# A change to a kernel

A Trainium2 kernel in Tile. Each change is traced through the code before it is run; then its result is given, and at the end why.

## The inputs

From the reference program:

~~~python
D_MODEL = 1024
BATCH = 1
SEQ = 1024
DEPTH = 1
DILATED_PATTERNS = ((128, 1), (512, 4), (2048, 16))
N_GROUPS = len(DILATED_PATTERNS)
HEADS_PER_GROUP = 4
N_HEADS_A = N_GROUPS * HEADS_PER_GROUP
HEAD_DIM = 128
QKV_WIDTH = N_HEADS_A * HEAD_DIM
ATTN_OUT = HEADS_PER_GROUP * HEAD_DIM
CONV_DIM = D_MODEL
CONV_WIDTH = 31
D_FF = 2816
FFN_CONV_WIDTH = 3
N_BUCKETS = 32
MAX_DISTANCE = 2048
IN_WIDTH = 3 * QKV_WIDTH + 2 * CONV_DIM + 2 * D_MODEL
RMS_EPS = 1e-6
LN_EPS = 1e-5
NEG_INF = -1e30
kernel_name = "hybrid_dilated_attn_conformer_convffn"
_drawn_inputs = setup_inputs
def setup_inputs(seed: int = 0) -> dict:
    key = jax.random.key(seed)
    ks = jax.random.split(key, 24)
    f32 = jnp.float32
    nrm = lambda k, shape, scale: jax.random.normal(k, shape, f32) * scale
    gain = lambda k, shape: 1.0 + 0.05 * jax.random.normal(k, shape, f32)
    return {
        "x": jax.random.normal(ks[0], (BATCH, SEQ, D_MODEL), f32),
        "w_in": nrm(ks[1], (DEPTH, D_MODEL, IN_WIDTH), D_MODEL ** -0.5),
        "b_gate": nrm(ks[2], (DEPTH, 2 * D_MODEL), 0.02),
        "rel_bias": nrm(ks[3], (N_BUCKETS, N_HEADS_A), 0.5),
        "w_attn_out": nrm(ks[4], (DEPTH, ATTN_OUT, D_MODEL), ATTN_OUT ** -0.5),
        "conv_dw_w": nrm(ks[5], (DEPTH, CONV_WIDTH, CONV_DIM), CONV_WIDTH ** -0.5),
        "conv_dw_b": nrm(ks[6], (DEPTH, CONV_DIM), 0.02),
        "conv_ln_g": gain(ks[7], (DEPTH, CONV_DIM)),
        "conv_ln_b": nrm(ks[8], (DEPTH, CONV_DIM), 0.02),
        "conv_pw_w": nrm(ks[9], (DEPTH, CONV_DIM, D_MODEL), CONV_DIM ** -0.5),
        "w_out": nrm(ks[10], (DEPTH, D_MODEL, D_MODEL), D_MODEL ** -0.5),
        "norm_mix_pre": gain(ks[11], (DEPTH, D_MODEL)),
        "norm_mix_post": gain(ks[12], (DEPTH, D_MODEL)),
        "norm_ffn_pre": gain(ks[13], (DEPTH, D_MODEL)),
        "norm_ffn_post": gain(ks[14], (DEPTH, D_MODEL)),
        "w_up": nrm(ks[15], (DEPTH, D_MODEL, 2 * D_FF), D_MODEL ** -0.5),
        "ffn_conv_w": nrm(ks[16], (DEPTH, FFN_CONV_WIDTH, 2 * D_FF), FFN_CONV_WIDTH ** -0.5),
        "ffn_conv_b": nrm(ks[17], (DEPTH, 2 * D_FF), 0.02),
        "w_down": nrm(ks[18], (DEPTH, D_FF, D_MODEL), D_FF ** -0.5),
    }
def setup_inputs(seed=0):
    import zlib
    import numpy as np
    out = dict(_drawn_inputs(seed))
    spreads = {}
    factors = {'b_gate': 8.0, 'conv_ln_b': 3.492, 'ffn_conv_b': 3.476}
    for name, (base, spread) in spreads.items():
        noise = np.random.default_rng([zlib.crc32(name.encode()), seed]).standard_normal(out[name].shape)
        drawn = base * np.exp(spread * noise) if base else spread * noise
        out[name] = __import__('jax').numpy.asarray(drawn.astype(out[name].dtype))
    for name, factor in factors.items():
        out[name] = (out[name] * factor).astype(out[name].dtype)
    return out
~~~

## The kernel

This version passes the check below. Parts that the changes do not touch are left out, as marked.

~~~python
import math
from contextlib import ExitStack
import numpy as np
import concourse.bass as bass
import concourse.tile as tile
from concourse import mybir
from concourse.masks import make_identity
from concourse._compat import with_exitstack
F32 = mybir.dt.float32
F32R = mybir.dt.float32r
I32 = mybir.dt.int32
AF = mybir.ActivationFunctionType
ALU = mybir.AluOpType
AX = mybir.AxisListType
P = 128
S = 1024
D = 1024
KC = D // P
NT = S // P
NH = 4
HD = 128
DFF = 2816
NF = DFF // P
TAPS = 31
RMS_EPS = 1e-6
# ... lines 26 to 32 left out
BCOLS = 1024
# ... lines 34 to 39 left out
    sel = np.zeros((33, BCOLS), np.float32)
    sel[32] = MASK
# ... lines 42 to 57 left out
        first = n == 0 if g == 0 else n % 2 == 0 if g == 1 else True
# ... lines 59 to 64 left out
def trunk_kernel(ctx: ExitStack, tc: tile.TileContext, a, out):
    nc = tc.nc
    PSUM = bass.MemoryType.PSUM
    const = ctx.enter_context(tc.tile_pool(name="const", bufs=1))
    wpool = ctx.enter_context(tc.tile_pool(name="wpool", bufs=1))
    dpool = ctx.enter_context(tc.tile_pool(name="dpool", bufs=32))
    psum = ctx.enter_context(tc.tile_pool(name="psum", bufs=1, space=PSUM))
    dram = ctx.enter_context(tc.tile_pool(name="dram", bufs=1, space=bass.MemoryType.DRAM))
    def pp_tile():
        return psum.tile([P, S], F32, tag="pp", name="pp", bufs=2)
    banks = [0]
    def ps_tile(shape=(P, 512), tag=None):
        if tag is None:
            tag = ("ps", "pt", "ps", "po")[banks[0] % 4]
            banks[0] += 1
        return psum.tile(list(shape), F32, tag=tag, name=tag, bufs=2 if tag == "ps" else 1)
    n_tiles = [0]
    def dt(dtype=F32, shape=(P, S)):
        n_tiles[0] += 1
        return dpool.tile(list(shape), dtype, tag="d", name=f"d{n_tiles[0]}", uniquify=True)
    def f(ap):
        return ap.bitcast(F32)
    ident = const.tile([P, P], F32, name="ident")
    make_identity(nc, ident)
    mix_g = const.tile([P, KC], F32, name="mix_g")
    ffn_g = const.tile([P, KC], F32, name="ffn_g")
    conv_w = const.tile([P, KC, TAPS], F32, name="conv_w")
    conv_b = const.tile([P, KC], F32, name="conv_b")
    gate_b = const.tile([P, 2 * KC], F32, name="gate_b")
# ... lines 94 to 105 stand in the diff
        t = pool.tile([P, n], F32, tag=f"{tag}t", name=f"{tag}t", bufs=2)
        nc.vector.tensor_scalar(h, ss, scale, eps, op0=ALU.mult, op1=ALU.add)
        nc.vector.tensor_scalar(t.bitcast(I32), h.bitcast(I32), 1, None, op0=ALU.logical_shift_right)
        nc.vector.tensor_scalar(y.bitcast(I32), t.bitcast(I32), -1.0, float(0x5F3759DF - (1 << 31)),
                                op0=ALU.mult, op1=ALU.add)
        nc.vector.tensor_scalar(h, h, 0.5, None, op0=ALU.mult)
        for _ in range(3):
            if n == 1:
                nc.vector.scalar_tensor_tensor(t, y, h, y, op0=ALU.mult, op1=ALU.mult)
            else:
                nc.vector.tensor_mul(t, y, y)
                nc.vector.tensor_mul(t, t, h)
            nc.vector.scalar_tensor_tensor(y, t, 1.5, y, op0=ALU.subtract, op1=ALU.mult)
        return y
    def transposed(rows, parts, gain, tag=None):
        n = len(rows)
        for k in range(KC):
            pt = ps_tile((P, n, P), tag)
            for t in range(n):
                nc.tensor.transpose(pt[:, t, :], rows[t][:, k * P:(k + 1) * P], ident)
            pt = pt.rearrange("p a b -> p (a b)")
            hi, lo = parts(k)
            nc.scalar.activation(hi, pt, AF.Copy, scale=gain[:, k:k + 1])
            nc.vector.scalar_tensor_tensor(lo, pt, gain[:, k:k + 1], f(hi), op0=ALU.mult, op1=ALU.subtract)
    def split(raw, shape, pool, tag, bufs):
        hi = pool.tile(list(shape), F32R, tag=f"{tag}h", name=f"{tag}h", bufs=bufs)
        lo = pool.tile(list(shape), F32R, tag=f"{tag}l", name=f"{tag}l", bufs=bufs)
        nc.scalar.copy(hi, raw)
        nc.vector.tensor_sub(lo, raw, f(hi))
        return hi, lo
    def load_pair(src, groups):
        res = []
        for g in range(groups):
            raw = wpool.tile([P, 2, 256], F32, tag="wr", name="wr", bufs=3)
            nc.sync.dma_start(raw, src[g])
            res.append(split(raw, (P, 2, 256), wpool, "w", 7))
        return res
    def load_v(g, k):
        raw = wpool.tile([P, NH * HD], F32, tag="wr", name="wr", bufs=3)
        nc.sync.dma_start(raw, a["w_v"][g, k])
        return split(raw, (P, NH * HD), wpool, "w", 7)
    def mm3(ps, lh, ll, rh, rl, first, last):
        nc.tensor.matmul(ps, lh, rh, start=first, stop=False)
        nc.tensor.matmul(ps, lh, rl, start=False, stop=False)
        nc.tensor.matmul(ps, ll, rh, start=False, stop=last)
    def project(w, c, x, ps, halves=(0, 1)):
        nk = 2 * len(w)
        cs = slice(c * P, c * P + P)
        for h in halves:
            for k in range(nk):
# ... lines 156 to 243 stand in the diff
                r = 4 if g == 1 else 8
                return ap.rearrange("p (i r) -> p r i", r=r)
            def blocks(ap, g):
                if g == 0:
                    return ap
                r = 4 if g == 1 else 8
                return ap.rearrange("p (r i) -> p r i", r=r)
            def values_of(g):
                vt = [dt(F32R, (P, NH, 2, HD)) for _ in range(NT)]
                st = 1 if g == 0 else 4 if g == 1 else 8
# ... lines 254 to 260 stand in the diff
                            ps = pv[t4 // 2][:, (t4 % 2) * 512:(t4 % 2) * 512 + 512]
                            sl = slice(o, o + (P - 1) * st + 1, st)
                            nc.tensor.matmul(ps, hTh[k][:, sl], wh, start=k == 0, stop=False)
                            nc.tensor.matmul(ps, hTh[k][:, sl], wl, start=False, stop=False)
                            nc.tensor.matmul(ps, hTl[k][:, sl], wh, start=False, stop=k == KC - 1)
                    for t4 in range(4):
                        src = pv[t4 // 2][:, (t4 % 2) * 512:(t4 % 2) * 512 + 512].rearrange("p (j c) -> p j c", c=HD)
                        dst = vt[half * 4 + t4]
                        nc.scalar.copy(dst[:, :, 0, :], src)
                        nc.vector.tensor_sub(dst[:, :, 1, :], src, f(dst[:, :, 0, :]))
                return vt
            def head(g, j, vt, n_out):
                bt = att.tile([P, 256], F32, tag="bias", name="bias", bufs=2)
# ... lines 274 to 280 left out
                qh, ql, kh, kl = (dt(F32R) for _ in range(4))
# ... lines 282 to 291 left out
            def core(g, j, bt, qk, vt):
# ... lines 293 to 298 left out
                    ps = ps_tile((P, 2, 256), "ps")
# ... lines 300 to 319 left out
                    pt = ps_tile((P, 4, P), "pt")
# ... lines 321 to 326 left out
                    po = ps_tile((P, 2, 2 * HD), "po")
# ... lines 328 to 339 left out
                def spill():
                    for scr, src in ((oscr, ost), (mscr, ml)):
# ... lines 342 to 344 left out
                        elif g == 1:
                            dst = scr.rearrange("(n q r) g j e -> q r n g j e", n=2, r=4)
                            for r in range(4):
                                nc.gpsimd.dma_start(dst[:, r, :, g, j, :], src[:, 2 * r:2 * r + 2, :])
                        else:
                            dst = scr.rearrange("(q b) g j e -> q b g j e", b=8)[:, :, g, j, :]
                            nc.gpsimd.dma_start(dst, src)
                ps = [scores(st) for st in steps[:2]]
                pe = softmax(steps[0], ps[0])
                for i, st in enumerate(steps):
                    if i + 2 < len(steps):
                        ps.append(scores(steps[i + 2]))
# ... lines 357 to 382 stand in the diff
            nc.scalar.dma_start(ln_g, a["ln_g"])
            nc.scalar.dma_start(ln_b, a["ln_b"])
            def nat_tile():
                return mid.tile([P, S], F32, tag="nat", name="nat", bufs=5)
            mls = mid.tile([P, NT, 3, NH, 2], F32, name="mls")
            beta = mid.tile([P, NT, 3, NH], F32, name="beta")
            wsum = mid.tile([P, NT, NH], F32, name="wsum")
# ... lines 390 to 405 left out
            def merge(n):
                if not aTh:
                    aTh.extend(dt(F32R) for _ in range(NH))
                    aTl.extend(dt(F32R) for _ in range(NH))
                ld = mid.tile([P, 3, NH, HD], F32, tag="ld", name="ld", bufs=2)
                nc.sync.dma_start(ld, oscr[n * P:(n + 1) * P])
                for g in range(3):
                    nc.vector.tensor_mul(ld[:, g], ld[:, g], beta[:, n, g].unsqueeze(2).to_broadcast((P, NH, HD)))
                nc.vector.tensor_add(ld[:, 0], ld[:, 0], ld[:, 1])
                nc.vector.tensor_add(ld[:, 0], ld[:, 0], ld[:, 2])
                pt = ps_tile((P, 4, P))
                for j in range(NH):
                    nc.tensor.transpose(pt[:, j, :], ld[:, 0, j, :], ident)
                cs = slice(n * P, (n + 1) * P)
                for j in range(NH):
# ... lines 421 to 431 stand in the diff
                for t in range(4 * h, 4 * h + 4):
                    x = nat_tile()
                    nc.sync.dma_start(x, convn[t * P:(t + 1) * P, :])
                    st = mid.tile([P, 2, 6], F32, tag="st", name="st", bufs=2)
# ... lines 436 to 439 left out
                    r = rsqrt_of(mv[:, 1:2], 1.0, LN_EPS, mid, "ln")
                    nc.vector.tensor_scalar(x, x, mv[:, 0:1], r, op0=ALU.subtract, op1=ALU.mult)
                    nat.append(x)
                for k in range(KC):
                    pt = ps_tile((P, 4, P))
# ... lines 445 to 447 left out
                    nc.scalar.activation(s, pt.rearrange("p a b -> p (a b)"), AF.Silu,
                                         scale=ln_g[:, k:k + 1], bias=ln_b[:, k:k + 1])
# ... lines 450 to 481 left out
        h2T, X = {}, {}
        tok = ctx.enter_context(tc.tile_pool(name="tok", bufs=1))
        def u_tile():
            return tok.tile([P, S], F32, tag="u", name="u", bufs=6)
        with tc.tile_pool(name="res", bufs=1) as res:
# ... lines 487 to 491 left out
                    raw = wpool.tile([P, 512], F32, tag="wr", name="wr", bufs=3)
# ... lines 493 to 502 left out
            for h in range(2):
                h2 = []
                for t in range(4):
# ... lines 506 to 515 left out
                    ss = res.tile([P, 4], F32, tag="ss", name="ss", bufs=2)
                    cols = [slice(q * 512, q * 512 + 512) for q in range(2)]
                    if T < NT - 1:
# ... lines 519 to 521 left out
                        po = oc
# ... lines 523 to 526 left out
                    for q, cs in enumerate(cols):
                        nc.vector.scalar_tensor_tensor(y[:, cs], po[:, cs], r, post[:, cs], op0=ALU.mult, op1=ALU.mult)
                        nc.vector.tensor_add(xr[:, cs], y[:, cs], xr[:, cs])
                        nc.scalar.activation(y[:, cs], xr[:, cs], AF.Square, accum_out=ss[:, 2 + q:3 + q])
                    nc.gpsimd.dma_start(x2s[T * P:(T + 1) * P, :], xr)
                    nc.vector.tensor_add(ss[:, 2:3], ss[:, 2:3], ss[:, 3:4])
                    r2 = rsqrt_of(ss[:, 2:3], 1.0 / D, RMS_EPS, res, "rp")
                    nc.vector.tensor_scalar(y, xr, r2, None, op0=ALU.mult)
                    h2.append(y)
                if h == 0:
                    for k in range(KC):
                        h2T[k] = dt(F32R, (P, 2, 512))
                    transposed(h2, lambda k: (h2T[k][:, 0], h2T[k][:, 1]), ffn_g)
        def parts(x):
# ... lines 541 to 550 stand in the diff
                c = k + 4 * n
                for t in range(4):
                    nc.tensor.transpose(pt[:, t, :], h2[t][:, c * P:c * P + P], ident)
                x = wide[k][:, n * 512:(n + 1) * 512]
                nc.scalar.activation(x, pt.rearrange("p a b -> p (a b)"), AF.Copy, scale=ffn_g[:, c:c + 1])
                X[("B12", "B22")[n], k] = parts(x)
        b12 = [w[:, 0:512] for w in wide]
        b22 = [w[:, 512:1024] for w in wide]
        ts = [u_tile() for _ in range(2)]
        ts = [ts[k // 2][:, (k % 2) * 512:(k % 2) * 512 + 512] for k in range(4)]
        for k in range(4):
            nc.vector.tensor_sub(ts[k], b12[k], f(h2T[k][:, 0]))
# ... lines 563 to 574 left out
    with tc.tile_pool(name="ffn", bufs=1) as ffn:
        fscr = dram.tile([NF, P, S], F32, name="fscr")
        uscr = dram.tile([2, 2, P, S], F32, name="uscr")
        def scaled(src, c):
            o = u_tile()
            nc.scalar.activation(o, src, AF.Identity, scale=ffn_w[:, c, 2:3], bias=ffn_b[:, c:c + 1])
            return o
        def taps(o, src, c):
            for k in (1, 0):
                d = 2 - k
                nc.vector.scalar_tensor_tensor(o[:, d:], src[:, :S - d], ffn_w[:, c, k:k + 1], o[:, d:],
                                               op0=ALU.mult, op1=ALU.add)
        def raw_tile(early=False):
            if early:
# ... lines 589 to 606 stand in the diff
            for h in range(2):
                for n, j in enumerate(js):
                    if n == 0:
                        both = pp_tile()
                        pss = [both[:, 0:512], both[:, 512:1024]]
                    else:
                        pss = [ps_tile(tag=tag) for tag in (("ps", "ps"), ("pt", "po"))[h]]
                    for c, ps in enumerate(pss):
                        for kh in range(2):
                            key = j, 2 * c + kh
                            if h == 0 or key not in kept:
                                w = wsplit(quadrant(*key))
                                if len(kept) < 7:
# ... lines 620 to 626 stand in the diff
                for c in range(2):
                    nc.gpsimd.dma_start(uscr[j, c], us[j, c])
        def plain_out(j):
            o = []
            for c in range(2):
                u = u_tile()
                nc.gpsimd.dma_start(u, uscr[j, c])
                o.append(scaled(u, c * NF + j))
                taps(o[c], u, c * NF + j)
# ... lines 636 to 678 stand in the diff
                self.ov = scaled(self.val, NF + self.j)
            def taps_gate(self):
                taps(self.og, self.gate, self.j)
            def gelu(self):
                nc.scalar.activation(self.og, self.og, AF.Gelu_apprx_tanh)
            def taps_val(self):
                taps(self.ov, self.val, NF + self.j)
            def join(self):
# ... lines 687 to 709 stand in the diff
        def finish(T, banks):
            xr = u_tile()
            nc.sync.dma_start(xr, x2s[T * P:(T + 1) * P, :])
            o = u_tile()
            nc.scalar.copy(o[:, cols[0]], banks[0])
            nc.vector.tensor_copy(o[:, cols[1]], banks[1])
            ss = ffn.tile([P, 2], F32, tag="ss", name="ss", bufs=2)
            for q, cs in enumerate(cols):
                sq = ffn.tile([P, 512], F32, tag="ws", name="sq", bufs=4)
                nc.scalar.activation(sq, o[:, cs], AF.Square, accum_out=ss[:, q:q + 1])
                nc.vector.tensor_mul(o[:, cs], o[:, cs], post[:, cs])
# ... lines 721 to 725 left out
        def down(h, late=3):
            wide = [pp_tile() for _ in range(2)]
            banks = [[w[:, cs] for cs in cols] for w in wide]
            banks += [[ps_tile(tag="ps") for _ in range(2)], [ps_tile(tag=tag) for tag in ("pt", "po")]]
            def load(k):
                ft = dt(F32R, (P, 2, 512))
                nc.gpsimd.dma_start(f(ft[:, 1]), fscr[k][:, h * 512:(h + 1) * 512])
                nc.scalar.copy(ft[:, 0], f(ft[:, 1]))
                nc.vector.tensor_sub(ft[:, 1], f(ft[:, 1]), f(ft[:, 0]))
                w = []
                for cs in cols:
                    raw = raw_tile()
                    nc.sync.dma_start(raw, a["w_down"][k * P:(k + 1) * P, cs])
                    w.append(wsplit(raw))
                return ft, w
# ... lines 741 to 758 left out
def _pairs(w, cols):
    K, N = w.shape
    blk = w.reshape(K // 256, 2, P, N // P, P)
    out = []
    for c0, c1 in cols:
        out.append(np.stack([blk[:, :, :, c0], blk[:, :, :, c1]], axis=3).transpose(0, 2, 1, 3, 4))
    return np.ascontiguousarray(np.stack(out).reshape(len(cols), K // 256, P, 2, 256))
def _quads(w, cols):
    blk = w.reshape(2, 4, P, w.shape[1] // P, P)
    out = [blk[:, :, :, c].transpose(0, 2, 1, 3).reshape(2, P, 512) for pair in cols for c in pair]
    return np.ascontiguousarray(np.stack(out).reshape(len(cols), 4, P, 512))
_OUT = ((1, S, D), "float32")
def _layout(i):
    w_in = i["w_in"][0]
    b = {"v": 24, "c_val": 36, "c_gate": 44, "g_a": 52, "g_c": 60}
    def vec(v):
        return np.ascontiguousarray(v.reshape(-1, P).T)
    two = [(2 * m, 2 * m + 1) for m in range(4)]
    return {
        "x": i["x"][0],
# ... lines 779 to 788 stand in the diff
        "w_up": _quads(i["w_up"][0], [(j, NF + j) for j in range(NF)]),
        "w_down": i["w_down"][0],
        "gate_b": vec(i["b_gate"][0]),
        "conv_w": np.ascontiguousarray(i["conv_dw_w"][0].reshape(TAPS, KC, P).transpose(2, 1, 0)),
        "conv_b": vec(i["conv_dw_b"][0]), "ln_g": vec(i["conv_ln_g"][0]), "ln_b": vec(i["conv_ln_b"][0]),
        "ffn_w": np.ascontiguousarray(i["ffn_conv_w"][0].reshape(3, 2 * NF, P).transpose(2, 1, 0)),
        "ffn_b": vec(i["ffn_conv_b"][0]),
    }
def kernel(**inputs):
    import concourse.bacc as bacc
    from concourse.bass_utils import run_bass_kernel_spmd
# ... lines 800 to 810 left out
~~~

## The check

Each version is built for the chip and then run in the instruction-level simulator with its race detector on. The run must end, and the outputs must be finite and agree with the reference within bounds. A version can fail by a data race, a semaphore race, a deadlock, NaN or inf, wrong values, a read of memory that it has not written, or a refusal by the build. The simulator fills memory that was never written with NaN and refuses most reads of bytes that still belong to an earlier tile. Tile gives a tile its slot at its first write; tiles of one tag take their slots in the order in which the code first writes them, while other ready work may be reordered; a deadlock over slots is found when the kernel is built.

## Change 1, to the kernel above

~~~diff
--- before.py
+++ after.py
@@ -94,12 +94,12 @@
     ffn_w = const.tile([P, 2 * NF, 3], F32, name="ffn_w")
     ffn_b = const.tile([P, 2 * NF], F32, name="ffn_b")
     def small_loads():
-        nc.scalar.dma_start(ffn_g, a["ffn_g"])
-        nc.scalar.dma_start(conv_w, a["conv_w"])
-        nc.scalar.dma_start(conv_b, a["conv_b"])
-        nc.scalar.dma_start(gate_b, a["gate_b"])
-        nc.scalar.dma_start(ffn_w, a["ffn_w"])
-        nc.scalar.dma_start(ffn_b, a["ffn_b"])
+        nc.gpsimd.dma_start(ffn_g, a["ffn_g"])
+        nc.gpsimd.dma_start(conv_w, a["conv_w"])
+        nc.gpsimd.dma_start(conv_b, a["conv_b"])
+        nc.gpsimd.dma_start(gate_b, a["gate_b"])
+        nc.gpsimd.dma_start(ffn_w, a["ffn_w"])
+        nc.gpsimd.dma_start(ffn_b, a["ffn_b"])
     def rsqrt_of(ss, scale, eps, pool, tag, n=1):
         h = pool.tile([P, n], F32, tag=f"{tag}h", name=f"{tag}h", bufs=2)
         y = pool.tile([P, n], F32, tag=f"{tag}y", name=f"{tag}y", bufs=2)
@@ -156,88 +156,266 @@
                 wh, wl = w[k // 2]
                 xh, xl = x(k, h)
                 mm3(ps[:, h * 512:h * 512 + 512], wh[:, k % 2, cs], wl[:, k % 2, cs], xh, xl, k == 0, k == nk - 1)
+    def wsplit(raw):
+        return split(raw, (P, 512), wpool, "w", 7)
+    WEIGHT = {"P1": "a11", "P2": "a12", "P3": "s4", "P4": "a22", "P5": "s1", "P6": "s2", "P7": "s3"}
+    OPERAND = {"P1": "B11", "P2": "B21", "P3": "B22", "P4": "T4", "P5": "T1", "P6": "T2", "P7": "T3"}
+    AT = {"P1": 2, "P5": 4, "P2": 7, "P6": 8, "P7": 10, "P3": 12, "P4": 13}
+    RAWS = ("a11", "a12", "a21", "a22")
+    AHEAD = 5
+    LO, HI = slice(0, 512), slice(512, 1024)
+    def product(ps, w, X, x, first, last, open_=False):
+        for k in range(4):
+            cs = slice(k * P, k * P + P)
+            xh, xl = X[x, k]
+            for n, (wp, xp) in enumerate(((w[0], xh), (w[0], xl), (w[1], xh))):
+                nc.tensor.matmul(ps, wp[:, cs], xp, start=first and k == 0 and n == 0,
+                                 stop=last and k == 3 and n == 2, skip_group_check=open_)
+    class Seven:
+        raws = {}
+        def __init__(self, src, X, j):
+            self.src, self.X, self.j = src, X, j
+            self.t = {}
+        def load(self, name, q):
+            self.t[name] = self.raws[name]()
+            nc.sync.dma_start(self.t[name], self.src[q])
+        def sum_(self, name, op, a, b):
+            self.t[name] = self.sum_tile()
+            getattr(nc.gpsimd, op)(self.t[name], self.t[a], self.t[b])
+        def split(self, p):
+            self.t[p] = wsplit(self.t[WEIGHT[p]])
+        def multiply(self, p):
+            if p == "P1":
+                self.b1, self.b2 = [ps_tile(tag=tag) for tag in (("ps", "ps"), ("pt", "po"))[self.n % 2]]
+            b = self.b1 if p in ("P1", "P2", "P3") else self.b2
+            product(b, self.t[p], self.X, OPERAND[p], p in ("P1", "P5"), False, True)
+        def take(self, p):
+            if p == "P5":
+                self.gate = self.out_tile()
+                nc.scalar.copy(self.gate[:, HI], self.b2)
+                nc.scalar.copy(self.b2, self.b1)
+            elif p == "P2":
+                nc.scalar.copy(self.gate[:, LO], self.b1)
+            elif p == "P6":
+                nc.scalar.copy(self.b1, self.b2)
+            elif p == "P7":
+                self.val = self.out_tile()
+                nc.vector.tensor_add(self.val[:, HI], self.b2, self.gate[:, HI])
+            elif p == "P3":
+                nc.vector.tensor_add(self.gate[:, HI], self.b1, self.gate[:, HI])
+            elif p == "P4":
+                nc.scalar.copy(self.val[:, LO], self.b2)
+        def steps(self):
+            yield from ((AT[p], 0, lambda p=p: self.multiply(p)) for p in AT)
+            yield from ((AT[p] - AHEAD, 2, lambda p=p: self.split(p)) for p in AT)
+            yield from ((AT[p], 5, lambda p=p: self.take(p)) for p in AT)
+            for at, name, q in ((-5, "a21", 2), (-5, "a22", 3), (-5, "a11", 0), (0, "a12", 1), (5, "a22", 3)):
+                yield at, 1, lambda name=name, q=q: self.load(name, q)
+            for at, *args in ((-3, "s1", "tensor_add", "a21", "a22"), (-2, "s3", "tensor_sub", "a11", "a21"),
+                              (-1, "s2", "tensor_sub", "s1", "a11"), (3, "s4", "tensor_sub", "a12", "s2")):
+                yield at, 3, lambda args=args: self.sum_(*args)
+            for at, what in self.after():
+                yield at, 4, what
+    def weave(pairs, sum_tile, extra=()):
+        todo = list((at, rank, -1, what) for at, rank, what in extra)
+        for n, pair in enumerate(pairs):
+            pair.n, pair.sum_tile = n, sum_tile
+            todo += [(7 * n + at, rank, n, what) for at, rank, what in pair.steps()]
+        with tc.manual_schedule():
+            for *_, what in sorted(todo, key=lambda x: x[:3]):
+                what()
     with ExitStack() as mix:
         hTh, hTl = [], []
         def full(xh, xl):
             return lambda k, h: (xh[k][:, h * 512:h * 512 + 512], xl[k][:, h * 512:h * 512 + 512])
         h_in = full(hTh, hTl)
-        with tc.tile_pool(name="xs", bufs=1) as xs:
-            xt = [dt() for _ in range(NT)]
-            for i in range(NT):
-                nc.sync.dma_start(xt[i], a["x"][i * P:(i + 1) * P, :])
-            nc.scalar.dma_start(mix_g, a["mix_g"])
-            hTh += [dt(F32R) for _ in range(KC)]
-            hTl += [dt(F32R) for _ in range(KC)]
-            first_w = None
-            for T0, n in ((0, 1), (1, 3), (4, 4)):
-                rows = xt[T0:T0 + n]
-                ss = xs.tile([P, 4], F32, tag="ss", name="ss", bufs=2)
-                for t in range(n):
-                    sq = xs.tile([P, D], F32, tag="sq", name="sq", bufs=2)
-                    nc.scalar.activation(sq, rows[t], AF.Square, accum_out=ss[:, t:t + 1])
-                r = rsqrt_of(ss[:, :n], 1.0 / D, RMS_EPS, xs, f"rx{n}", n)
-                for t in range(n):
-                    if n == 4 and t == 3:
-                        nc.scalar.mul(rows[t], rows[t], r[:, t:t + 1])
-                    else:
-                        nc.vector.tensor_scalar(rows[t], rows[t], r[:, t:t + 1], None, op0=ALU.mult)
-                ts = slice(T0 * P, (T0 + n) * P)
-                transposed(rows, lambda k: (hTh[k][:, ts], hTl[k][:, ts]), mix_g)
-                if not first_w:
-                    first_w = [load_v(0, k) for k in range(4)]
-            small_loads()
         convn = dram.tile([S, D], F32, name="convn")
         oscr = dram.tile([S, 3, NH, HD], F32, name="oscr")
         mscr = dram.tile([S, 3, NH, 2], F32, name="mscr")
         sigc = dram.tile([KC, P, S], F32, name="sigc")
         vscr = dram.tile([12, BCOLS], F32, name="vscr")
         bscr = dram.tile([12, P, BW[0]], F32, name="bscr")
+        cinscr = dram.tile([KC, P, S], F32, name="cinscr")
+        def conv_taps(m, cin, acc):
+            yield lambda: nc.vector.tensor_scalar(acc, cin[:, 0:S], conv_w[:, m, 0:1], conv_b[:, m:m + 1],
+                                                  op0=ALU.mult, op1=ALU.add)
+            for k in range(1, TAPS):
+                yield lambda k=k: nc.vector.scalar_tensor_tensor(acc, cin[:, k:k + S], conv_w[:, m, k:k + 1], acc,
+                                                                 op0=ALU.mult, op1=ALU.add)
+        def conv_half(nat, acc, q, tag=None):
+            pt = ps_tile((P, 4, P), "pt") if tag is None else pp_tile()[:, 0:512].rearrange("p (a b) -> p a b", b=P)
+            for k in range(4):
+                nc.tensor.transpose(pt[:, k, :], acc[:, (4 * q + k) * P:(4 * q + k + 1) * P], ident)
+            nc.scalar.copy(nat[:, q * 512:(q + 1) * 512], pt.rearrange("p a b -> p (a b)"))
+        def conv_store(m, nat):
+            nc.gpsimd.dma_start(
+                convn.rearrange("(n p) (m c) -> p n m c", p=P, c=P)[:, :, m, :],
+                nat[:, 0:S].rearrange("p (n c) -> p n c", c=P))
+        with tc.tile_pool(name="pre", bufs=1) as pre:
+            def raw_tile():
+                return pre.tile([P, 512], F32, tag="wq", name="wq", bufs=2)
+            def early_tile():
+                return wpool.tile([P, 512], F32, tag="wr", name="wr", bufs=3)
+            def u_tile():
+                return pre.tile([P, S], F32, tag="u", name="u", bufs=4)
+            def cin_tile():
+                return pre.tile([P, TAPS - 1 + S], F32, tag="cin", name="cin", bufs=2)
+            xt = [dt() for _ in range(NT)]
+            for i in range(4):
+                nc.sync.dma_start(xt[i], a["x"][i * P:(i + 1) * P, :])
+            nc.scalar.dma_start(mix_g, a["mix_g"])
+            small_loads()
+            hTh += [dt(F32R) for _ in range(KC)]
+            hTl += [dt(F32R) for _ in range(KC)]
+            def norm_rows(T0, n):
+                rows = xt[T0:T0 + n]
+                ss = pre.tile([P, 4], F32, tag="ss", name="ss", bufs=2)
+                for t in range(n):
+                    sq = dt()
+                    nc.scalar.activation(sq, rows[t], AF.Square, accum_out=ss[:, t:t + 1])
+                r = rsqrt_of(ss[:, :n], 1.0 / D, RMS_EPS, pre, f"rx{n}", n)
+                for t in range(n):
+                    if n == 4 and t >= 2:
+                        nc.scalar.mul(rows[t], rows[t], r[:, t:t + 1])
+                    else:
+                        nc.vector.tensor_scalar(rows[t], rows[t], r[:, t:t + 1], None, op0=ALU.mult)
+                return rows
+            for T0, n in ((0, 1), (1, 3)):
+                ts = slice(T0 * P, (T0 + n) * P)
+                transposed(norm_rows(T0, n), lambda k: (hTh[k][:, ts], hTl[k][:, ts]), mix_g)
+            X = {}
+            for k in range(KC):
+                for b, h in (("B11", LO), ("B12", HI)) if k < 4 else (("B21", LO), ("B22", HI)):
+                    X[b, k % 4] = (hTh[k][:, h], hTl[k][:, h])
+            cins = [cin_tile() for _ in range(2)]
+            kept = {}
+            def glu_plain(h):
+                for j in range(2):
+                    if j == 0:
+                        both = pp_tile()
+                        pss = [both[:, LO], both[:, HI]]
+                    else:
+                        pss = [ps_tile(tag=tag) for tag in (("ps", "ps"), ("pt", "po"))[h]]
+                    for c, ps in enumerate(pss):
+                        for kh in range(2):
+                            key = j, 2 * c + kh
+                            if h == 0 or key not in kept:
+                                raw = early_tile()
+                                nc.sync.dma_start(raw, a["w_glu"][key])
+                                w = wsplit(raw)
+                                if len(kept) < 6:
+                                    kept[key] = w
+                            else:
+                                w = kept[key]
+                            product(ps, w, X, ("B11", "B21", "B12", "B22")[2 * h + kh], kh == 0, kh == 1)
+                    cs = slice(TAPS - 1 + h * 512, TAPS - 1 + (h + 1) * 512)
+                    nc.scalar.activation(cins[j][:, cs], pss[0], AF.Sigmoid)
+                    nc.vector.tensor_mul(cins[j][:, cs], pss[1], cins[j][:, cs])
+            for cin in cins:
+                nc.gpsimd.memset(cin[:, 0:TAPS - 1], 0.0)
+            glu_plain(0)
+            for i in range(4, 8):
+                nc.sync.dma_start(xt[i], a["x"][i * P:(i + 1) * P, :])
+            rows = norm_rows(4, 4)
+            def parts(x, hi, lo):
+                nc.scalar.copy(hi, x)
+                nc.vector.tensor_sub(lo, x, f(hi))
+            wide = [u_tile() for _ in range(4)]
+            for k in range(4):
+                for n, tag in enumerate(("pt", "po")):
+                    pt = ps_tile((P, 4, P), tag)
+                    c = k + 4 * n
+                    for t in range(4):
+                        nc.tensor.transpose(pt[:, t, :], rows[t][:, c * P:c * P + P], ident)
+                    x = wide[k][:, n * 512:(n + 1) * 512]
+                    nc.scalar.activation(x, pt.rearrange("p a b -> p (a b)"), AF.Copy, scale=mix_g[:, c:c + 1])
+                    parts(x, hTh[c][:, HI], hTl[c][:, HI])
+            def operand(name, k, x):
+                t = dt(F32R, (P, 2, 512))
+                parts(x, t[:, 0], t[:, 1])
+                X[name, k] = (t[:, 0], t[:, 1])
+            b12 = [w[:, LO] for w in wide]
+            b22 = [w[:, HI] for w in wide]
+            sums = [dt() for _ in range(2)]
+            sums = [sums[k // 2][:, (LO, HI)[k % 2]] for k in range(4)]
+            for k in range(4):
+                nc.vector.tensor_sub(sums[k], b12[k], f(X["B11", k][0]))
+                nc.vector.tensor_sub(sums[k], sums[k], f(X["B11", k][1]))
+                operand("T1", k, sums[k])
+            for k in range(4):
+                nc.vector.tensor_sub(sums[k], b22[k], sums[k])
+                operand("T2", k, sums[k])
+            for k in range(4):
+                nc.gpsimd.tensor_sub(b12[k], b22[k], b12[k])
+                operand("T3", k, b12[k])
+            for k in range(4):
+                nc.vector.tensor_sub(sums[k], f(X["B21", k][0]), sums[k])
+                nc.vector.tensor_add(sums[k], sums[k], f(X["B21", k][1]))
+                operand("T4", k, sums[k])
+            glu_plain(1)
+            class Mix(Seven):
+                raws = {"a11": raw_tile, "a12": raw_tile, "a21": early_tile, "a22": early_tile}
+                out_tile = staticmethod(u_tile)
+            class Glu(Mix):
+                def after(self):
+                    g = lambda: self.gate
+                    return ((13, lambda: nc.scalar.activation(g(), g(), AF.Sigmoid)),
+                            (14, lambda: nc.vector.tensor_mul(g(), g(), self.val)),
+                            (15, lambda: nc.gpsimd.dma_start(cinscr[self.j], g())))
+            class Gates(Mix):
+                def open_(self, x, m):
+                    nc.scalar.activation(x, x, AF.Sigmoid, bias=gate_b[:, KC + m:KC + m + 1])
+                def after(self):
+                    m = 2 * self.j
+                    return ((13, lambda: self.open_(self.gate, m)),
+                            (14, lambda: nc.gpsimd.dma_start(sigc[m], self.gate)),
+                            (14, lambda: self.open_(self.val, m + 1)),
+                            (15, lambda: nc.gpsimd.dma_start(sigc[m + 1], self.val)))
+            extra = []
+            acc = [None]
+            def conv_start():
+                acc[0] = pre.tile([P, S], F32, tag="acc", name="acc", bufs=1)
+            for m, at in ((0, 3), (1, 40)):
+                cin = cins[m]
+                extra.append((at, 0, conv_start))
+                for i in range(TAPS):
+                    extra.append((at + i, 4.5, lambda m=m, cin=cin, i=i: list(conv_taps(m, cin, acc[0]))[i]()))
+                for q in range(2):
+                    extra.append((at + TAPS + 1 + q, -1, lambda cin=cin, q=q: conv_half(cin, acc[0], q, "pp")))
+                extra.append((at + TAPS + 4, 4.5, lambda m=m, cin=cin: conv_store(m, cin)))
+            weave([Glu(a["w_glu"][m], X, m) for m in range(2, KC)] + [Gates(a["w_gc"][m], X, m) for m in range(4)],
+                  lambda: pre.tile([P, 512], F32, tag="ws", name="ws", bufs=4), extra)
         with tc.tile_pool(name="att", bufs=1) as att:
             relb = att.tile([33, 12], F32, name="relb")
             sel = att.tile([33, BCOLS], F32, tag="cin", name="sel", bufs=2)
             vrow = att.tile([12, BCOLS], F32, tag="cin", name="vrow", bufs=2)
             nc.vector.memset(relb[32:33, :], 1.0)
-            nc.scalar.dma_start(relb[0:32, :], a["rel_bias"])
-            nc.scalar.dma_start(sel, a["sel"])
+            nc.gpsimd.dma_start(relb[0:32, :], a["rel_bias"])
+            nc.gpsimd.dma_start(sel, a["sel"])
             for h in range(2):
                 pv = ps_tile()
                 nc.tensor.matmul(pv[:12, :], relb, sel[:, h * 512:(h + 1) * 512], start=True, stop=True)
                 nc.vector.tensor_copy(vrow[:, h * 512:(h + 1) * 512], pv[:12, :])
-            nc.scalar.dma_start(vscr, vrow)
+            nc.gpsimd.dma_start(vscr, vrow)
             for g in range(3):
-                nc.scalar.dma_start(
+                nc.gpsimd.dma_start(
                     bscr[4 * g:4 * g + 4, :, :BW[g]],
                     vscr[4 * g:4 * g + 4, BOFF[g]:BOFF[g] + BW[g]].unsqueeze(1).to_broadcast((4, P, BW[g])))
             ready = []
-            def conv(m, cin):
+            def conv(m):
+                cin = att.tile([P, TAPS - 1 + S], F32, tag="cin", name="cin", bufs=2)
                 acc = att.tile([P, S], F32, tag="acc", name="acc", bufs=2)
+                nc.gpsimd.memset(cin[:, 0:TAPS - 1], 0.0)
+                nc.gpsimd.dma_start(cin[:, TAPS - 1:], cinscr[m])
                 with tc.high_priority(offset=-LAG):
-                    nc.vector.tensor_scalar(acc, cin[:, 0:S], conv_w[:, m, 0:1], conv_b[:, m:m + 1],
-                                            op0=ALU.mult, op1=ALU.add)
-                    for k in range(1, TAPS):
-                        nc.vector.scalar_tensor_tensor(acc, cin[:, k:k + S], conv_w[:, m, k:k + 1], acc,
-                                                       op0=ALU.mult, op1=ALU.add)
+                    for tap in conv_taps(m, cin, acc):
+                        tap()
                 ready.append((m, cin, acc))
             def conv_out():
                 m, nat, acc = ready.pop(0)
                 for q in range(2):
-                    pt = ps_tile((P, 4, P), "pt")
-                    for k in range(4):
-                        nc.tensor.transpose(pt[:, k, :], acc[:, (4 * q + k) * P:(4 * q + k + 1) * P], ident)
-                    nc.scalar.copy(nat[:, q * 512:(q + 1) * 512], pt.rearrange("p a b -> p (a b)"))
-                nc.gpsimd.dma_start(
-                    convn.rearrange("(n p) (m c) -> p n m c", p=P, c=P)[:, :, m, :],
-                    nat[:, 0:S].rearrange("p (n c) -> p n c", c=P))
-            def glu(m):
-                w = load_pair(a["w_glu"][m], 4)
-                pv, pg = pp_tile(), pp_tile()
-                cin = att.tile([P, TAPS - 1 + S], F32, tag="cin", name="cin", bufs=2)
-                project(w, 1, h_in, pg)
-                nc.scalar.activation(cin[:, TAPS - 1:], pg, AF.Sigmoid)
-                project(w, 0, h_in, pv)
-                nc.vector.memset(cin[:, 0:TAPS - 1], 0.0)
-                nc.vector.tensor_mul(cin[:, TAPS - 1:], pv, cin[:, TAPS - 1:])
-                conv(m, cin)
+                    conv_half(nat, acc, q)
+                conv_store(m, nat)
             def perm(ap, g):
                 if g == 0:
                     return ap
@@ -254,7 +432,7 @@
                 for half in range(2):
                     pv = [pp_tile() for _ in range(2)]
                     for k in range(KC):
-                        wh, wl = first_w[k] if (g, half) == (0, 0) and k < 4 else load_v(g, k)
+                        wh, wl = load_v(g, k)
                         for t4 in range(4):
                             T = half * 4 + t4
                             o = T * P if g == 0 else (T % 2) * 512 + T // 2 if g == 1 else T
@@ -357,26 +535,26 @@
                     nxt = softmax(steps[i + 1], ps[i + 1]) if i + 1 < len(steps) else None
                     values(st, pe)
                     pe = nxt
-            glus = {(0, 0): [0], (0, 1): [1], (0, 3): [2], (1, 1): [3], (1, 3): [4], (2, 1): [5], (2, 3): [6, 7]}
+            convs = {(0, 0): [2], (0, 2): [3], (1, 0): [4], (1, 2): [5], (2, 0): [6], (2, 2): [7]}
             for g in range(3):
                 vt = values_of(g)
                 for j in range(NH):
-                    head(g, j, vt, 0 if j % 2 == 0 else len(ready) if (g, j) == (2, 3) else min(len(ready), 1))
-                    for m in glus.get((g, j), ()):
-                        glu(m)
-            def gates(mp, which, sink):
-                w = load_pair(a["w_gate"][which * 4 + mp], 4)
+                    head(g, j, vt, j % 2 if (g, j) != (2, 3) else 0)
+                    for m in convs.get((g, j), ()):
+                        conv(m)
+            ga = {}
+            def gates(mp):
+                w = load_pair(a["w_gate"][mp], 4)
                 for c in range(2):
                     m = 2 * mp + c
                     pg = pp_tile()
                     project(w, c, h_in, pg)
-                    sg = dt()
-                    nc.scalar.activation(sg, pg, AF.Sigmoid, bias=gate_b[:, which * KC + m:which * KC + m + 1])
-                    sink(m, sg)
-            for mp in range(4):
-                gates(mp, 1, lambda m, sg: nc.sync.dma_start(sigc[m], sg))
-                if mp % 2:
-                    conv_out()
+                    ga[m] = dt()
+                    nc.scalar.activation(ga[m], pg, AF.Sigmoid, bias=gate_b[:, m:m + 1])
+            for mp in range(2):
+                gates(mp)
+            while ready:
+                conv_out()
         with tc.tile_pool(name="mid", bufs=1) as mid:
             ln_g = mid.tile([P, KC], F32, name="ln_g")
             ln_b = mid.tile([P, KC], F32, name="ln_b")
@@ -421,11 +599,10 @@
                     nc.scalar.copy(aTh[j][:, cs], pt[:, j, :])
                     nc.vector.tensor_sub(aTl[j][:, cs], pt[:, j, :], f(aTh[j][:, cs]))
             weights()
-            ga = {}
-            for mp in range(4):
-                gates(mp, 0, ga.__setitem__)
-                merge(2 * mp)
-                merge(2 * mp + 1)
+            for n in range(NT):
+                if n % 4 == 0:
+                    gates(2 + n // 4)
+                merge(n)
             cT = {}
             def norm_half(h):
                 nat = []
@@ -541,10 +718,11 @@
             t = dt(F32R, (P, 2, 512))
             nc.scalar.copy(t[:, 0], x)
             nc.vector.tensor_sub(t[:, 1], x, f(t[:, 0]))
-            return t
+            return t[:, 0], t[:, 1]
         wide = []
         for k in range(4):
-            X["B11", k], X["B21", k] = h2T[k], h2T[k + 4]
+            for n, b in enumerate(("B11", "B21")):
+                X[b, k] = (h2T[k + 4 * n][:, 0], h2T[k + 4 * n][:, 1])
             wide.append(dt())
             for n, tag in enumerate(("pt", "po")):
                 pt = ps_tile((P, 4, P), tag)
@@ -589,18 +767,9 @@
                 return wpool.tile([P, 512], F32, tag="wr", name="wr", bufs=3)
             return ffn.tile([P, 512], F32, tag="wq", name="wq", bufs=5)
         def quadrant(j, q):
-            raw = raw_tile(j < 2)
+            raw = raw_tile(True)
             nc.sync.dma_start(raw, a["w_up"][j, q])
             return raw
-        def wsplit(raw):
-            return split(raw, (P, 512), wpool, "w", 7)
-        def product(ps, w, x, first, last, open_=False):
-            for k in range(4):
-                cs = slice(k * P, k * P + P)
-                xh, xl = X[x, k][:, 0], X[x, k][:, 1]
-                for n, (wp, xp) in enumerate(((w[0], xh), (w[0], xl), (w[1], xh))):
-                    nc.tensor.matmul(ps, wp[:, cs], xp, start=first and k == 0 and n == 0,
-                                     stop=last and k == 3 and n == 2, skip_group_check=open_)
         def up_plain(js):
             us = {(j, c): u_tile() for j in js for c in range(2)}
             kept = {}
@@ -620,7 +789,7 @@
                                     kept[key] = w
                             else:
                                 w = kept[key]
-                            product(ps, w, ("B11", "B21", "B12", "B22")[2 * h + kh], kh == 0, kh == 1)
+                            product(ps, w, X, ("B11", "B21", "B12", "B22")[2 * h + kh], kh == 0, kh == 1)
                     for c, ps in enumerate(pss):
                         nc.scalar.copy(us[j, c][:, h * 512:(h + 1) * 512], ps)
             for j in js:
@@ -636,43 +805,11 @@
             nc.scalar.activation(o[0], o[0], AF.Gelu_apprx_tanh)
             nc.vector.tensor_mul(o[0], o[0], o[1])
             nc.gpsimd.dma_start(fscr[j], o[0])
-        WEIGHT = {"P1": "a11", "P2": "a12", "P3": "s4", "P4": "a22", "P5": "s1", "P6": "s2", "P7": "s3"}
-        OPERAND = {"P1": "B11", "P2": "B21", "P3": "B22", "P4": "T4", "P5": "T1", "P6": "T2", "P7": "T3"}
-        AT = {"P1": 2, "P5": 4, "P2": 7, "P6": 8, "P7": 10, "P3": 12, "P4": 13}
-        AHEAD = 5
-        class Seven:
+        class Up(Seven):
+            raws = {name: (lambda: ffn.tile([P, 512], F32, tag="wq", name="wq", bufs=5)) for name in RAWS}
+            out_tile = staticmethod(u_tile)
             def __init__(self, j):
-                self.j = j
-                self.t = {}
-            def load(self, name, q):
-                self.t[name] = quadrant(self.j, q)
-            def sum_(self, name, op, a, b):
-                self.t[name] = ffn.tile([P, 512], F32, tag="ws", name="ws", bufs=4)
-                getattr(nc.gpsimd, op)(self.t[name], self.t[a], self.t[b])
-            def split(self, p):
-                self.t[p] = wsplit(self.t[WEIGHT[p]])
-            def multiply(self, p):
-                if p == "P1":
-                    self.b1, self.b2 = [ps_tile(tag=tag) for tag in (("ps", "ps"), ("pt", "po"))[self.j % 2]]
-                b = self.b1 if p in ("P1", "P2", "P3") else self.b2
-                product(b, self.t[p], OPERAND[p], p in ("P1", "P5"), False, True)
-            def take(self, p):
-                lo, hi = slice(0, 512), slice(512, 1024)
-                if p == "P5":
-                    self.gate = u_tile()
-                    nc.scalar.copy(self.gate[:, hi], self.b2)
-                    nc.scalar.copy(self.b2, self.b1)
-                elif p == "P2":
-                    nc.scalar.copy(self.gate[:, lo], self.b1)
-                elif p == "P6":
-                    nc.scalar.copy(self.b1, self.b2)
-                elif p == "P7":
-                    self.val = u_tile()
-                    nc.vector.tensor_add(self.val[:, hi], self.b2, self.gate[:, hi])
-                elif p == "P3":
-                    nc.vector.tensor_add(self.gate[:, hi], self.b1, self.gate[:, hi])
-                elif p == "P4":
-                    nc.scalar.copy(self.val[:, lo], self.b2)
+                super().__init__(a["w_up"][j], X, j)
             def scale_gate(self):
                 self.og = scaled(self.gate, self.j)
             def scale_val(self):
@@ -687,23 +824,11 @@
                 nc.vector.tensor_mul(self.og, self.og, self.ov)
             def store(self):
                 nc.gpsimd.dma_start(fscr[self.j], self.og)
-            def steps(self):
-                yield from ((AT[p], 0, lambda p=p: self.multiply(p)) for p in AT)
-                yield from ((AT[p] - AHEAD, 2, lambda p=p: self.split(p)) for p in AT)
-                yield from ((AT[p], 5, lambda p=p: self.take(p)) for p in AT)
-                for at, name, q in ((-5, "a21", 2), (-5, "a22", 3), (-5, "a11", 0), (0, "a12", 1), (5, "a22", 3)):
-                    yield at, 1, lambda name=name, q=q: self.load(name, q)
-                for at, *args in ((-3, "s1", "tensor_add", "a21", "a22"), (-2, "s3", "tensor_sub", "a11", "a21"),
-                                  (-1, "s2", "tensor_sub", "s1", "a11"), (3, "s4", "tensor_sub", "a12", "s2")):
-                    yield at, 3, lambda args=args: self.sum_(*args)
-                for at, what in ((13, self.scale_gate), (14, self.taps_gate), (14, self.scale_val), (15, self.gelu),
-                                 (15, self.taps_val), (16, self.join), (17, self.store)):
-                    yield at, 4, what
+            def after(self):
+                return ((13, self.scale_gate), (14, self.taps_gate), (14, self.scale_val), (15, self.gelu),
+                        (15, self.taps_val), (16, self.join), (17, self.store))
         up_plain((0, 1))
-        todo = [(7 * n + at, rank, n, what) for n in range(NF - 2) for at, rank, what in Seven(n + 2).steps()]
-        with tc.manual_schedule():
-            for *_, what in sorted(todo, key=lambda x: x[:3]):
-                what()
+        weave([Up(n + 2) for n in range(NF - 2)], lambda: ffn.tile([P, 512], F32, tag="ws", name="ws", bufs=4))
         post = dt()
         nc.scalar.dma_start(post, a["norm_ffn_post"].to_broadcast((P, D)))
         cols = [slice(q * 512, q * 512 + 512) for q in range(2)]
@@ -779,10 +904,11 @@
         "mix_g": vec(i["norm_mix_pre"][0]), "norm_mix_post": i["norm_mix_post"],
         "ffn_g": vec(i["norm_ffn_pre"][0]), "norm_ffn_post": i["norm_ffn_post"],
         "rel_bias": i["rel_bias"], "sel": bias_selector(),
-        "w_glu": _pairs(w_in, [(b["c_val"] + m, b["c_gate"] + m) for m in range(KC)]),
+        "w_glu": _quads(w_in, [(b["c_gate"] + m, b["c_val"] + m) for m in range(KC)]),
+        "w_gc": _quads(w_in, [(b["g_c"] + m, b["g_c"] + m + 1) for m in range(0, KC, 2)]),
         "w_qk": _pairs(w_in, [(h, 12 + h) for h in range(12)]),
         "w_v": np.ascontiguousarray(w_in[:, b["v"] * P:(b["v"] + 12) * P].reshape(KC, P, 3, 512).transpose(2, 0, 1, 3)),
-        "w_gate": _pairs(w_in, [(b["g_a"] + m, b["g_a"] + m + 1) for m in range(0, 16, 2)]),
+        "w_gate": _pairs(w_in, [(b["g_a"] + m, b["g_a"] + m + 1) for m in range(0, KC, 2)]),
         "w_attn_out": _pairs(i["w_attn_out"][0], two),
         "conv_pw": _pairs(i["conv_pw_w"][0], two),
         "w_out": i["w_out"][0],
~~~

### Trace

1. Hunks in order.
- `small_loads` moves six constant loads from the scalar queue to gpsimd.
- `Seven`, `product`, `wsplit` and `weave` move to the top and become generic. They touch tags `wr`, `wq`, `w`, `ws`, `u` and PSUM `ps`, `pt`, `po`.
- Pool `xs` becomes `pre`, with tags `wq` 2, `u` 4, `cin` 2, `acc` 1, `ws` 4. `sq` moves into `dpool`. `glu_plain`, operands T1..T4 and the weave of `Glu` and `Gates` are added, with a new DRAM tile `cinscr`.
- In `att`, bias DMAs move to gpsimd, `conv` loads from `cinscr`, and `glus` becomes `convs`.
- `first_w` goes away.
- `gates` is reduced to the g_a half, writing `ga`; two calls come before `mid` and two inside it.
- FFN: `X` holds pairs of slices, `quadrant` always uses `wr`, and `Up` subclasses `Seven`.
- Layout: `w_glu` becomes quads with the gate first, `w_gc` is new, and `w_gate` shrinks to the g_a columns.

2. Layout. `_quads` stacks per column block an array `(2, P, 512)`, so q = 2*c + kh. With `(c_gate + m, c_val + m)`, q 0 and 1 are the gate, and 2 and 3 the value. `glu_plain` uses `key = j, 2 * c + kh`, applies Sigmoid to `pss[0]` and multiplies by `pss[1]`; `Glu.after` applies Sigmoid to `self.gate` and multiplies by `self.val`. The order agrees. For `w_gc`, `Gates` sends `self.gate` to `sigc[m]` and `self.val` to `sigc[m + 1]` with m = 2*j, and the bias column is `KC + m`, matching the old `which = 1`. The remaining `w_gate` has four pairs, and calls 0, 1, 2, 3 cover them. Indices hold.

3. SBUF space while `pre` is open; this is large, so bytes are added.
- `dpool`: 32 x 4096 = 131072.
- `wpool`: 3 x 2048 + 14 x 2048 = 34816.
- `pre`: wq 4096, u 16384, cin 2 x 4224 = 8448, acc 4096, ws 8192, ss 64, nine rsqrt tags 576; total 41856.
- Printed `const` tiles: about 2400.
The sum is 210144. The Trainium skill's SBUF page gives about 208 KiB usable, 212992 bytes. The printed tiles fit with about 2.8 KB over.

4. Weight slots in `glu_plain`. Tag `w` has seven slots for each half, and `if len(kept) < 6` keeps six. At h = 0, keys (0,0)..(0,3), (1,0), (1,1) are kept; (1,2) takes the seventh slot and (1,3) waits for its product. At h = 1 the last two are loaded again. No cycle arises from this tag.

5. PSUM in the opening. `transposed` rotates over the one-bank tags, `glu_plain(0)` uses one `pp` and two `ps`, the second half's transposes use `pt` and `po`, and `glu_plain(1)` uses one `pp` with `pt` and `po`. Each tile is read out by a scalar or vector instruction before its tag is needed again. Nothing is held across.

6. Slots of tag `d`. `dpool` has `bufs=32`, unchanged, and every `dt()` carries `tag="d"`. The opening writes xt 0..3, some `sq`, and hTh and hTl (16 together). Before the operands, the count is at most 8 xt + 16 hT + `sq` tiles, each `sq` being free after its single Square. The rows of xt are free after their transposes. When the operand section begins, 16 hT tiles must stay, because `full(hTh, hTl)`, `values_of` and `gates` read them later.

7. Does the operand section fit in the remaining 16 slots? The lines are `sums = [dt() for _ in range(2)]`, and in `operand`, `t = dt(F32R, (P, 2, 512))`, called four times each for T1, T2, T3, T4. That is 16 operand tiles of 4096 bytes plus 2 sum tiles. `wide` is not in this tag, since it comes from `u_tile`. By hand:
- After `sums[0]` and T1 k = 0: 16 + 1 + 1 = 18.
- After T2: 16 + 2 + 8 = 26.
- After T3: 16 + 2 + 12 = 30.
- T4 k = 0 and k = 1: 31, then 32, full.
- T4 k = 2: needs a slot. `sums[0]` and `sums[1]` lie in the first sum tile, whose last read is `parts` for T4 k = 1. It can be released; the count stays 32.
- T4 k = 3: needs a slot with 16 hT + 15 operands + the second sum tile = 32 live.
The sixteenth operand is first written by `nc.scalar.copy(hi, x)` with x = `sums[3]`, the HI half of the second sum tile. That tile therefore cannot be released before the write which itself needs the slot. The demand is 33 tiles for 32 slots.

8. Can another of the 32 leave first? Candidates are T1..T3 tiles. `OPERAND` maps P5 to T1, P6 to T2, P7 to T3, and each of the ten pairs multiplies all of them, so their release waits for the tenth pair. Pair 0 opens `self.b2` in `ps`, and its P4 multiplies by T4 for k = 0..3 before `take("P4")` empties that bank. Pair 2 needs those `ps` banks, and so on; odd pairs chain likewise through `pt` and `po`, to pair 9. So the last read of T1 depends on T4 k = 3. The hT tiles are read still later in `att`. Could `glu_plain(1)` running early help? It releases no `d` tile, since its operands are hT slices.

9. Does the reordering permitted by Tile avoid it? Only ready work may move, and tiles of one tag are first written in code order. The read of `sums[3]` and the write of the new tile are one instruction, so no order separates them. The FFN's `wide` uses `dt()` while its `ts` uses `u_tile()`; there the tiles live to the end of the operand work sit outside tag `d`. Here those roles are exchanged, and the count of step 7 stands on its own.

10. Remaining places. `sum_` runs tensor_add and tensor_sub on gpsimd with SBUF operands, which is legal; `take` reads PSUM only on scalar and vector. `cinscr[j]` is written by `Glu` for j = 2..7 and read by `conv` for m = 2..7, the same set; blocks 0 and 1 reach `convn` through `cins`. The `cin` halos are set by `memset` in both pools. In `conv_half` with "pp", scalar writes 1024 columns of a 1054-column tile after `acc` is complete. `Up` passes `a["w_up"][j]` and X as `Seven` expects. No fault is found here.

11. Weighing. The only fault met is the slot cycle on tag `d`: 16 hT, 15 operands and a sum tile hold every slot when T4 k = 3 asks for one, and the sum tile waits on that very write. It holds on every schedule, and such a cycle is found when the kernel is built, before simulation could show anything else. The forecast is a deadlock.

Verdict before the run: it deadlocks (chance of passing: 4 in 100).

### Result

The version deadlocked.

~~~text
DeadlockException: Deadlock detected!
Tile d50_576 (needed by I-577, InstTensorCopy from kernel.py::321) is waiting for a slot of tag 'd' of pool 'dpool' (bufs=32); all of that tag's slots are held by d10_111, d11_112, d12_113, d13_114, d14_115, d15_116, d16_117, d17_118, d18_119, d19_120, d20_121, d21_122, d22_123, d23_124, d24_125, d34_506, d35_509, d36_514, d37_519, d38_524, d39_528, d40_532, d41_536, d42_540, d43_544, d44_548, d45_552, d46_556, d47_561, d48_566, d49_571, d9_110.
Tile wr_1057 (needed by I-1058, InstDMACopy from kernel.py::181) is waiting for a slot of tag 'wr' (without tag= or offset=, a tile's tag is its name) of pool 'wpool' (bufs=3); all of that tag's slots are held by wr_906, wr_991, wr_993.
If the tiles on a line above must be live at the same time, raise bufs= for their tag or give some of them another tag.
  line 933, in kernel: with tile.TileContext(nc, schedule_with_timeline_sim=True) as tc:
~~~

## Trying a fix

Step 7 found it: `d50_576` is T4 k = 3, and the 32 holders are `d9` to `d24` (hT), `d35` to `d49` (operands) and `d34_506` (second sum). The `wr_1057` wait follows from the stalled P4. The sums need room outside tag `d`; `ws` has it.

~~~diff
--- before.py
+++ after.py
@@ -337,6 +337,5 @@
             b12 = [w[:, LO] for w in wide]
             b22 = [w[:, HI] for w in wide]
-            sums = [dt() for _ in range(2)]
-            sums = [sums[k // 2][:, (LO, HI)[k % 2]] for k in range(4)]
+            sums = [pre.tile([P, 512], F32, tag="ws", name="ws", bufs=4) for _ in range(4)]
             for k in range(4):
                 nc.vector.tensor_sub(sums[k], b12[k], f(X["B11", k][0]))
~~~

Tag `d` now needs 16 hT and 16 operand tiles, exactly 32. The four sums fill the four `ws` slots that `pre` already reserves, so the space total does not grow, and their last reads precede the weave's first `ws` write and depend on nothing in the weave. Within the weave at most four `ws` tiles and three `wr` tiles overlap. The remaining risk is a later fault that the build never reached. Chance of passing: 77 in 100.

The patched version passed the check.

The pass confirms that tag `d` was the blockage and that the `wr` wait went with it; it was not run on a chip. The patch cures the fault and keeps the whole change. The first `ws` sums of the weave now wait for the last reads of the four `sums` tiles. The `acc` slot, first written only in the weave, could likely hold the second sum tile instead, which no run tested.

## Why change 1 failed

The rule that decides is the check's own: a tile takes its slot at its first write, so a tag must have a free slot at that write. An instruction that reads the last tile to be released and first writes the waiting one cannot supply it.

Before the change no such demand arose here. The opening held 8 `xt` and 16 hT tiles in tag `d`, the Square outputs were in pool `xs`, and there were no T1 to T4 operands or `sums`.

On a chip. The build stops while the instructions are being ordered, so no program exists and nothing reaches a chip.

The trace in hindsight. Step 7 decided it, with "16 hT + 15 operands + the second sum tile = 32 live". Step 8 closed the escape through earlier releases, and step 9 the one through reordering. The trace did not foresee the `wr` wait, which went away with the first fault. The recounted space total of step 3, 210144 bytes, leaves about 2,700 under the usable total of about 212,800, less than one more 4096-byte `d` slot, so by that count raising `bufs` to 33 would not have fitted. The patched version, which moves only the sums, passed, so this check met no further fault in the space, layout, `cinscr` and PSUM that steps 2 to 5 and 10 examine. Step 9's comparison with the FFN rests partly on left-out lines; the forecast does not need it.

To carry over. When a change puts both scratch tiles and long-lived results in one fixed-size tag, count the live tiles at each result's first write. If every slot is held, ask whether some holder can be released without that write; none can when each holder's last use is that same instruction or depends on it.
